# A change to a kernel

A Trainium2 kernel in raw Bass. Each change is traced through the code before it is run; then its result is given, and at the end why.

## The inputs

From the reference program:

~~~python
D_MODEL = 1024
BATCH = 1
SEQ = 512
DEPTH = 2
GRID_W = 64
N_MEM = 256
EPS = 1e-6
POOL_WIDTH = D_MODEL // 2
POOL_GROUPS = 4
POOL_GROUP_W = POOL_WIDTH // POOL_GROUPS
POOL_WINDOWS = (2, 4, 8, 16)
MLA_HEADS = 8
MLA_NOPE = 64
MLA_ROPE = 32
MLA_V = 64
MLA_QK = MLA_NOPE + MLA_ROPE
Q_LORA = D_MODEL // 4
KV_LORA = D_MODEL // 8
ROPE_THETA = 10000.0
Q_BLOCK = 128
W_IN_EVEN = POOL_WIDTH + Q_LORA + KV_LORA + MLA_ROPE
MIX_EVEN = POOL_WIDTH + MLA_HEADS * MLA_V
NA_HEADS = 16
NA_HEAD_DIM = 64
NA_KH = 8
NA_KW = 16
NA_WIDTH = NA_HEADS * NA_HEAD_DIM
MEM_HEADS = 4
MEM_HEAD_DIM = D_MODEL // MEM_HEADS
D_FF = 4 * D_MODEL
CTX_LEN = 256
N_RET_HEADS = 4
RET_HEAD_DIM = 128
N_GLA_HEADS = 4
GLA_KEY_DIM = 64
GLA_VAL_DIM = 128
GLA_GATE_RANK = 16
GLA_GATE_NORM = 16.0
D_FF_2 = 4 * D_MODEL
CHUNK = 64
ROPE_BASE = 10000.0
LN2 = 0.6931471805599453
RET_W = N_RET_HEADS * RET_HEAD_DIM
GLA_K = N_GLA_HEADS * GLA_KEY_DIM
GLA_V = N_GLA_HEADS * GLA_VAL_DIM
MIX_W = RET_W + GLA_V
def setup_inputs(seed=0):
    out = dict(first_inputs(seed))
    for name, value in second_inputs(seed + 1).items():
        if name != "x":
            out[name + "_2"] = value
    return out
def setup_inputs(seed=0):
    import zlib
    import numpy as np
    out = dict(_drawn_inputs(seed))
    spreads = {}
    factors = {'mix_norm_g': 4.163,
     'xattn_norm_g': 8.0,
     'mem_q_g': 8.0,
     'mem_tok_norm_g': 8.0,
     'mem_k_g': 8.0,
     'pool_scale': 4.696,
     'q_lora_g': 8.0,
     'kv_lora_g': 8.0,
     'mla_q_g': 8.0,
     'mla_k_g': 8.0,
     'na_q_g': 8.0,
     'na_k_g': 8.0,
     'na_rpb': 7.082,
     'ctx_2': 2.776,
     'norm1_g_2': 8.0,
     'gla_gate_b_2': 8.0,
     'gla_norm_g_2': 28.604,
     'norm2_g_2': 8.0,
     'final_g_2': 7.203}
    for name, (base, spread) in spreads.items():
        noise = np.random.default_rng([zlib.crc32(name.encode()), seed]).standard_normal(out[name].shape)
        drawn = base * np.exp(spread * noise) if base else spread * noise
        out[name] = jnp.asarray(drawn.astype(out[name].dtype))
    for name, factor in factors.items():
        out[name] = (out[name] * factor).astype(out[name].dtype)
    return out
~~~

## The kernel

This version passes the check below. Parts that the changes do not touch are left out, as marked.

~~~python
from contextlib import ExitStack
import concourse.bass as bass
import numpy as np
from concourse import mybir
F = mybir.dt.float32
R = mybir.dt.float32r
ALU = mybir.AluOpType
ACT = mybir.ActivationFunctionType
AX = mybir.AxisListType.X
EPS = 1e-6
S, C, D = 512, 256, 1024
NEG = -1.0e30
# ... lines 13 to 29 left out
class Engine:
    def __init__(self, sem):
        self.sem, self.n, self.queue, self.seen = sem, 0, [], {}
    def wait(self, *tokens):
        for t in tokens:
            if t is None:
                continue
            if isinstance(t, list):
                self.wait(*t)
                continue
            sem, value = t
            if self.seen.get(id(sem), 0) < value:
                self.seen[id(sem)] = value
                self.queue.append((None, sem, value))
    def __call__(self, fn, *tokens, inc=True):
        self.wait(*tokens)
        self.queue.append((fn, self.sem if inc else None, 1))
        if inc:
            self.n += 1
            return (self.sem, self.n)
        return None
    def last(self):
        return (self.sem, self.n)
    def emit(self, eng):
        for fn, sem, value in self.queue:
            if fn is None:
                eng.wait_ge(sem, value)
            else:
                ins = fn(eng)
                if sem is not None:
                    ins.then_inc(sem, value)
class Loader(Engine):
    def __init__(self):
        super().__init__(None)
        self.count = {}
    def load(self, sem, dst, src, *tokens):
        self.wait(*tokens)
        self.queue.append((lambda e, d=dst, s=src: e.dma_start(d, s), sem, 16))
        self.count[id(sem)] = self.count.get(id(sem), 0) + 16
        return (sem, self.count[id(sem)])
class Ring:
    def __init__(self, bufs):
        self.bufs, self.free, self.i = bufs, [[] for _ in bufs], -1
    def next(self):
        self.i = (self.i + 1) % len(self.bufs)
        return self.i, self.bufs[self.i], self.free[self.i]
def rows(ap):
    return ap.rearrange("(k p) n -> p k n", p=128)
MARKS = []
NPE = [0]
def program(nc, A, out):
    def mark(n):
        MARKS.append((n, sum(1 for q in pe.queue if q[0] is not None)))
# ... lines 83 to 94 stand in the diff
    def place(shape, dt=F, offset=None):
        names[0] += 1
        n = int(np.prod(shape[1:])) * 4
        if offset is None:
            offset, at[0] = at[0], at[0] + (n + 31) // 32 * 32
        assert offset + n <= end, (shape, offset, n, end)
        return nc.alloc_sbuf_tensor_at(f"t{names[0]}", shape, dt, offset=offset)
    class Area:
        def __init__(self, base):
            self.at = base
        def __call__(self, shape, dt=F):
            t = place(shape, dt, self.at)
            self.at += (int(np.prod(shape[1:])) * 4 + 31) // 32 * 32
            return t
    X = place([128, 8, S])
    Y = place([128, 4096])
    CX = Y[:, 0:2048].rearrange("p (k t) -> p k t", k=8)
    memK = Y[:, 0:2048].rearrange("p (k t) -> p k t", k=8)
    memV = Y[:, 2048:4096].rearrange("p (i n) -> p i n", i=2)
    STG = [place([128, 2048]) for _ in range(2)]
# ... lines 115 to 117 left out
    MOD = [place([128, 48, 2]) for _ in range(2)]
    GM = place([128, 4, 8])
    SC = place([128, 16, 2])
    SIL = place([128, 8, 2])
    LG = place([128, 48])
    SQ = Ring([place([128, S]) for _ in range(2)])
    RS = Ring([place([128, S]) for _ in range(2)])
    TMP = Ring([place([128, S]) for _ in range(2)])
    ST4 = Ring([place([128, 4]) for _ in range(8)])
    DYN = at[0]
# ... lines 128 to 133 stand in the diff
        o = COFF[name]
        w = dict(CSTS)[name] if cols is None else cols
        return CST[0:rows_, o:o + w]
# ... lines 137 to 145 stand in the diff
    def load(dst, src, *tokens, s=None, new=False):
        if new:
            groups[0] += 1
            misc["group"] = sem(f"s_load{groups[0]}")
        return sp.load(misc["group"] if s is None else s, dst, src, *tokens)
# ... lines 151 to 169 stand in the diff
                f1(j + 1)
            f2(j)
    q4 = [0, 256, 512, 768]
    p_cols("kv", A["w_mem_kv"], range(0, 2048, 256))
    for l in range(2):
# ... lines 175 to 177 left out
        else:
            p_cols("qkv", A["w_qkv_o"][0], range(0, 3072, 256))
# ... lines 180 to 186 stand in the diff
        p_cols("out", A["w_out_2"][l], q4)
        p_ff(A["w_mlp1_2"][l], A["w_mlp2_2"][l])
# ... lines 189 to 211 stand in the diff
                        w = slice(1024 * h, 1024 * h + 1024)
# ... lines 213 to 222 left out
                    return
# ... lines 224 to 248 stand in the diff
    def tr(o, i, *tokens, inc=False, n=128):
        return pe(lambda e: e.transpose(o, i, cst("ident", n, n)), *tokens, inc=inc)
    def a_fn(o, i, f, *tokens, **kw):
        return act(lambda e: e.activation(o, i, f, **kw), *tokens)
    def d_tt(o, a, b, op, *tokens):
        return dve(lambda e: e.tensor_tensor(o, a, b, op), *tokens)
    def d_ts(o, a, s1, s2, op0, op1, *tokens):
        return dve(lambda e: e.tensor_scalar(o, a, s1, s2, op0, op1), *tokens) if op1 is not None else \
            dve(lambda e: e.tensor_scalar(o, a, s1, None, op0), *tokens)
    def d_stt(o, a, s1, b, op0, op1, *tokens):
        return dve(lambda e: e.scalar_tensor_tensor(out=o, in0=a, scalar=s1, in1=b, op0=op0, op1=op1), *tokens)
    def d_cp(o, a, *tokens):
        return dve(lambda e: e.tensor_copy(o, a), *tokens)
    def split(hi, lo, src, *tokens):
        t = a_fn(hi, src, ACT.Copy, *tokens)
        u = d_tt(lo, src, hi.bitcast(F), ALU.subtract, t, *tokens)
        return [t, u]
# ... lines 266 to 275 stand in the diff
            i, sq, free = SQ.next()
            t = a_fn(sq[0:rows_, 0:n], s_, ACT.Square, free, tokens)
            last = j == len(srcs) - 1
# ... lines 279 to 307 stand in the diff
        pairs = [tiles[i:i + 2] for i in range(0, len(tiles), 2)]
        held = []
        for pr in pairs:
            base = 3 * setno[0]
            setno[0] ^= 1
            for mi, m in enumerate(pr):
# ... lines 314 to 316 left out
                for (t0, n) in segs:
                    if n == 512:
                        views.append((P[base + mi][:, :], t0, n, base + mi))
                    else:
# ... lines 321 to 338 stand in the diff
                    t = lastt
# ... lines 340 to 346 left out
            for bk in {b for b, _ in cf}:
# ... lines 348 to 354 stand in the diff
        for ti, i in enumerate(toks):
            bk = base + ti // 2
# ... lines 357 to 366 stand in the diff
        W.give(t)
        got, ends = {}, {}
        for (i, pv, t, bk) in held:
            ends[bk] = t
        for (i, pv, t, bk) in held:
            t = ends[bk]
            got.setdefault(bk, []).append(evac(i, pv, t, cb))
        for bk, l in got.items():
            bf[bk] = l
    tog = [0]
    def cp(o, i, *tokens, scale=None, who=None):
        tog[0] ^= 1
        if tog[0] if who is None else who:
            if scale is not None:
                return a_fn(o, i, ACT.Copy, *tokens, scale=scale)
            return a_fn(o, i, ACT.Copy, *tokens)
# ... lines 383 to 412 stand in the diff
                    x, tb, fr = TMP.next()
                    v = tb[:, 0:n]
                    u = a_fn(v, pv, ACT.Relu, t, fr)
                    rd.append(u)
# ... lines 417 to 432 stand in the diff
        for j in range(8):
# ... lines 434 to 443 stand in the diff
            nrm = []
# ... lines 445 to 485 left out
        def pv(h):
# ... lines 487 to 498 stand in the diff
            if h + 1 < nh:
                sc(h + 1)
            if h:
# ... lines 502 to 507 stand in the diff
        bf[bank] = [t1]
        res = []
        for s_, g, d_ in zip(srcs, gains, dsts):
            res.append(d_stt(d_, s_, g, r, ALU.mult, ALU.mult, t3, tok))
        RS.free[i] = [res[-1]]
        return res
    def rotate(x, n, perm, rows_, cos, sin, tok, bank=7):
# ... lines 515 to 518 left out
        t1 = d_tt(v, o, sin, ALU.mult, t, fr, tok)
        bf[bank] = [t1]
        t2 = d_tt(x, x, cos, ALU.mult, t)
        t3 = d_tt(x, x, v, ALU.add, t1, t2)
# ... lines 523 to 538 stand in the diff
    t_c = load(CST[:, :], A["cst"], new=True)
    t_c = load(VEC[:, :], A["vec"])
    W.pump(0)
    ar = Area(D1)
# ... lines 543 to 549 left out
    for e in (pe, act, dve):
        e.wait(t_x)
# ... lines 552 to 564 left out
    xt[0] = transpose_in(XIN, X[:, :, :])
# ... lines 566 to 568 left out
    t1 = d_ts(LG[:, 16:32], LG[:, 0:16], -1.0, 1.0, ALU.mult, ALU.add, t)
    t2 = a_fn(LG[:, 32:48], LG[:, 16:32], ACT.Ln, t1)
# ... lines 571 to 578 left out
    th = norm_to_hr(MT, C, S, lambda k: vec("mt_g", k), None, tm)
    memt = []
# ... lines 581 to 585 left out
        lin_block(HR, list(range(8)), [(S, C)], ev_k, 256, th, m0=2 * b)
# ... lines 587 to 591 left out
        lin_tok([4, 5], ev_v, th, b)
# ... lines 593 to 608 stand in the diff
        U = ar([128, S + 32])
        U2 = ar([128, S + 32])
        INV = ar([128, 4, S])
        PW = ar([128, 4, 128])
        WQ = ar([128, 2, 768])
        WKV = ar([128, 1024])
        tw = load(INV[:, :, :], A["poolinv"], new=True)
        tw = load(PW[:, :, :], A["pool_w"][0].rearrange("g c d -> c g d"))
        tw = load(WQ[:, :, :], rows(A["w_uq"][0]))
        tw = load(WKV[:, :], A["w_ukv"][0])
# ... lines 619 to 625 stand in the diff
                cp_ = d_cp(U[:, 16:16 + S], pv, t, busy[0])
                a, b = U, U2
                lo, hi = 8, 8 + S + 15
                t1 = d_tt(b[:, lo:hi], a[:, lo - 1:hi - 1], a[:, lo:hi], ALU.add, cp_)
# ... lines 630 to 638 left out
                t1 = d_tt(b[:, 16:16 + S], a[:, 16:16 + S], INV[:, m, :], ALU.mult, t1, tw)
                t1 = d_tt(b[:, 16:16 + S], b[:, 16:16 + S], pv, ALU.subtract, t1)
# ... lines 641 to 648 stand in the diff
                return [rd]
# ... lines 650 to 658 left out
        lin_block(HR, list(range(8)), lat, ev, 256, th, tiles=[(96, 6), (128, 7)])
        v = [CQ[:, 0, :], CQ[:, 1, :]]
# ... lines 661 to 673 stand in the diff
        tv = []
        for i in range(4):
            t = mm(P[i][:, :].rearrange("p (h n) -> p h n", n=64), CKV[:, 128 * i:128 * i + 128], WKVh[:, :, 64:128],
                   True, True, bf[i], inc=True)
            u = cp(V[:, i, :], P[i][:, :], t)
            bf[i] = [u]
            tv.append(u)
        qk = {}
        def prep(h):
            i, b, free = QK.next()
            q, k = b[:, 0, :], b[:, 1, :]
            for kk in range(2):
                t = mm(P[4][0:96, :], WQ[:, kk, 96 * h:96 * h + 96], CQ[:, kk, :], kk == 0, kk == 1,
                       bf[4] if kk == 0 else None, inc=kk == 1)
            t = a_fn(q, P[4][0:96, :], ACT.Copy, t, free)
            bf[4] = [t]
            t = head_norm([q], S, cst("ones", 96, 96), 1.0 / 96, 96, [vec("mlaq_g", 0, 1, 96)], [q], [t])
            tq_ = rotate(q, S, cst("perm96", 96, 96), 96, CS[:, :], SN[:, :], t + [tr_])
            t = mm(P[5][0:64, :], WKVh[:, h, 0:64], CKV[:, :], True, True, bf[5], inc=True)
            t = a_fn(k[0:64, :], P[5][0:64, :], ACT.Copy, t, free)
            bf[5] = [t]
            u = a_fn(k[64:96, :], KR[64:96, :], ACT.Copy, free)
            t = head_norm([k], S, cst("ones", 96, 96), 1.0 / 96, 96, [vec("mlak_g", 0, 1, 96)], [k], [t, u])
            tk_ = rotate(k, S, cst("perm96", 96, 96), 96, CS[:, :], SN[:, :], t + [tr_])
            qk[h] = (i, q, k, [tq_, tk_])
        def scores(h, qt):
            if h not in qk:
                prep(h)
# ... lines 702 to 713 stand in the diff
        def __call__(self, shape, dt=F):
# ... lines 715 to 727 stand in the diff
            tqk.append(u)
# ... lines 729 to 733 left out
        for b in range(4):
# ... lines 735 to 744 stand in the diff
        def biasof(h):
            if h not in bt:
                i, b, free = BT.next()
                g = A["bounce"]
                for half in range(2):
                    base = 128 + 64 * 465 * h + 15 - 31 * half
                    src = bass.AP(g.tensor, base, [[464, 64], [31, 16], [1, 64]])
                    t = load(b[64 * half:64 * half + 64, :, :], src, free, t_b, s=s_bias[i])
                m = cst("namask").rearrange("p (a k) -> p a k", a=1).broadcast_to([128, 16, 64])
                u = d_tt(b[:, :, :], b[:, :, :], m, ALU.add, t)
                bt[h] = (i, b, u)
# ... lines 756 to 763 stand in the diff
            return 64 * (h % 2), 64 * (h % 2) + 64
# ... lines 765 to 780 stand in the diff
            tqs.append(u)
# ... lines 782 to 784 left out
        tn = []
        for h in range(4):
# ... lines 787 to 802 stand in the diff
    n_rpb = 16 * 64 * 465
    t = load(A["bounce"][0:128].rearrange("(a n) -> a n", a=1), ZB[0:1, :], tz, s=s_bounce)
    t = load(A["bounce"][128 + n_rpb:256 + n_rpb].rearrange("(a n) -> a n", a=1), ZB[0:1, :], tz, s=s_bounce)
    for h in range(0, 16, 4):
        t = load(A["bounce"][128 + 29760 * h:128 + 29760 * (h + 4)].rearrange("(h c n) -> h c n", h=4, c=64),
                 bass.AP(A["na_rpb"].tensor, 465 * h, [[465, 4], [0, 64], [1, 465]]), s=s_bounce)
# ... lines 809 to 830 stand in the diff
        t_x = load(CIN[i][:, :], A["ctx_2"][0, 128 * i:128 * i + 128, :], new=i == 0)
    pe.wait(t_x)
    transpose_in(CIN, CX)
    barrier()
# ... lines 835 to 838 left out
        return t
# ... lines 840 to 854 stand in the diff
        K = ar([128, 4, T])
        V = ar([128, 6, 512])
        CT = ar([128, XR])
        DR = ar([128, XR])
        tq, tk = {}, {}
        segs_q = both if need_ctx else lat
# ... lines 861 to 875 left out
        def ev_v(dst, scale=None):
# ... lines 877 to 893 left out
        barrier()
        dve.wait(t_d)
# ... lines 896 to 951 left out
        barrier()
        mark('proj_gla')
        ar = Area(D1 + 4 * T * 4)
# ... lines 955 to 963 left out
        def ev_gqk(m, views, t):
# ... lines 965 to 970 left out
            return rd
# ... lines 972 to 986 stand in the diff
            lin_block(HR, list(range(8)), segs_q, ev_gate(MG, 0), 256, th, m0=2 * b)
        lin_block(HR, list(range(8)), both, ev_d, 256, th, tiles=[(128, 0)])
        dve(lambda e: e.memset(DT[32:33, :], 1.0))
        barrier()
        for e in (pe,):
            e.wait(t_up)
        mark('gla')
        a2 = AreaPair(Area(HRoff), HRoff + 49152, Area(rest))
        G = a2([128, 6, 256])
        QD = a2([128, 2, T])
        KI = a2([128, 2, T])
# ... lines 998 to 1002 left out
        for d in range(2):
# ... lines 1004 to 1109 left out
            barrier()
        for h in range(4):
            for (t0, n) in segs_q:
                v = O[:, h, t0:t0 + n]
                o, t2 = sumsq([v], cst("ones"), 6 + h % 2, 0, n, 128, [])
                i, r, t1, t3 = rstd(o, n, 1.0 / 128, 128, t2)
                bf[6 + h % 2] = [t1]
                t = d_stt(v, v, vec(f"gla_g{l}"), r, ALU.mult, ALU.mult, t3)
# ... lines 1118 to 1151 stand in the diff
            ev.append(u)
        t_o = load(out[0, 128 * i:128 * i + 128, :], OT[i][:, :], ev, s=s_out)
    sp.wait(t_o)
    assert W.takes == len(plan), (W.takes, len(plan))
    NPE[0] = sum(1 for q in pe.queue if q[0] is not None)
    with nc.Block() as block:
        @block.sync
        def _(e):
            sp.emit(e)
        @block.tensor
        def _(e):
            pe.emit(e)
        @block.scalar
        def _(e):
            act.emit(e)
# ... lines 1167 to 1176 stand in the diff
    i = np.arange(128)
# ... lines 1178 to 1198 left out
    c0 = np.clip(col - 8, 0, 48)
# ... lines 1200 to 1211 left out
    ar = (row[None, :] * fr[:, None]).astype(f4).astype(np.float64)
# ... lines 1213 to 1236 left out
    for n, src in two.items():
# ... lines 1238 to 1257 left out
def build(nc, arrays):
    A = {n: nc.dram_tensor(f"in_{n}", x.shape, F, kind="ExternalInput").ap() for n, x in arrays.items()}
    A["bounce"] = nc.dram_tensor("bounce", (16 * 64 * 465 + 256,), F).ap()
# ... lines 1261 to 1270 left out
~~~

## The check

Each version is built for the chip and then run in the instruction-level simulator with its race detector on. The run must end, and the outputs must be finite and agree with the reference within bounds. A version can fail by a data race, a semaphore race, a deadlock, NaN or inf, wrong values, a read of memory that it has not written, or a refusal by the build. The simulator fills memory that was never written with NaN and refuses most reads of bytes that still belong to an earlier tile. The race detector takes semaphore waits and drains, with what follows from them, as order. Queue order serves between TensorE's matmuls and transposes, except in the row-tile case below; on another engine it does not order a compute instruction's write after an earlier compute instruction's read, whatever the distance. It also counts as data races, when nothing orders them, two engines on one PSUM bank and 32-partition quadrant, reads included; two matmuls from different row tiles of one tiling mode into one bank and quadrant; and two Pool instructions in which different Q7 cores both read or both write the same 16 partitions, the cores being counted from each operand's start partition. A wait on an engine's compute instruction covers its earlier compute instructions. Most reads of SBUF or PSUM bytes last written under another tensor's name are refused, padding included.

## Change 1, to the kernel above

~~~diff
--- before.py
+++ after.py
@@ -83,12 +83,14 @@
     ctx = ExitStack()
     def sem(name):
         return ctx.enter_context(nc.semaphore(name))
-    s_pe, s_act, s_dve, s_pool = sem("s_pe"), sem("s_act"), sem("s_dve"), sem("s_pool")
+    s_pe, s_act, s_dve = sem("s_pe"), sem("s_act"), sem("s_dve")
     s_stg = [sem("s_stg0"), sem("s_stg1")]
     s_out = sem("s_out")
     s_bias = [sem("s_bias0"), sem("s_bias1")]
     s_bounce = sem("s_bounce")
-    pe, act, dve, pool, sp = Engine(s_pe), Engine(s_act), Engine(s_dve), Engine(s_pool), Loader()
+    s_ada = [sem("s_ada0"), sem("s_ada1")]
+    pe, act, dve = Engine(s_pe), Engine(s_act), Engine(s_dve)
+    sp, pl = Loader(), Loader()
     at = [16512]
     end = 229344
     names = [0]
@@ -128,6 +130,8 @@
     HRoff = DYN
     HR = place([128, 2, 8, S + C], R, DYN)
     D1 = DYN + 2 * 8 * (S + C) * 4
+    D1S = DYN + 2 * 8 * S * 4
+    print("DYN", DYN, "left", end - DYN)
     P = [ctx.enter_context(nc.psum_tensor(f"ps{i}", [128, 512], F)) for i in range(8)]
     bf = [[] for _ in range(8)]
     def cst(name, rows_=128, cols=None):
@@ -137,9 +141,10 @@
     def vec(name, i=0, n=1, rows_=128):
         o = VOFF[name] + i
         return VEC[0:rows_, o:o + n]
-    def barrier():
-        every = [e.last() for e in (pe, act, dve, pool) if e.n]
-        for e in (pe, act, dve, pool, sp):
+    cur = {"HR": HR}
+    def barrier(*engines):
+        every = [e.last() for e in (pe, act, dve) if e.n]
+        for e in engines or (pe, act, dve, sp, pl):
             e.wait(*every)
     misc = {}
     groups = [0]
@@ -151,19 +156,15 @@
     plan = []
     def p_cols(name, w, c0s):
         for c0 in c0s:
-            plan.append((rows(w)[:, :, c0:c0 + 256], 8, 256, False))
-    def p_ff(w1, w2, ada=None):
+            plan.append((rows(w)[:, :, c0:c0 + 256], 8, 256))
+    def p_ff(w1, w2):
         def one(lst):
             for b in lst:
                 plan.append(b)
-                if ada is not None and ada[1] < 24:
-                    c0 = 256 * ada[1]
-                    plan.append((rows(ada[0])[:, :, c0:c0 + 256], 8, 256, True))
-                    ada[1] += 1
         def f1(j):
-            one([(rows(w1)[:, :, 512 * j + 256 * b:512 * j + 256 * b + 256], 8, 256, False) for b in range(2)])
+            one([(rows(w1)[:, :, 512 * j + 256 * b:512 * j + 256 * b + 256], 8, 256) for b in range(2)])
         def f2(j):
-            one([(rows(w2)[:, 4 * j:4 * j + 4, 512 * b:512 * b + 512], 4, 512, False) for b in range(2)])
+            one([(rows(w2)[:, 4 * j:4 * j + 4, 512 * b:512 * b + 512], 4, 512) for b in range(2)])
         f1(0)
         for j in range(8):
             if j < 7:
@@ -180,7 +181,7 @@
             p_cols("out", A["w_out_o"][0], q4)
         p_cols("mq", A["w_mem_q"][l], q4)
         p_cols("mo", A["w_mem_o"][l], q4)
-        p_ff(A["w_ff1"][l], A["w_ff2"][l], [A["ada_w_2"][l], 0])
+        p_ff(A["w_ff1"][l], A["w_ff2"][l])
     for l in range(2):
         p_cols("ret", A["w_in_2"][l], range(0, 2048, 256))
         p_cols("gla", A["w_in_2"][l], [2048, 2304, 2560, 2816, 3072, 3328, 3360])
@@ -189,23 +190,22 @@
     class Stream:
         def __init__(self):
             self.dmas, self.convs, self.takes = 0, 0, 0
+            self.held = None
             self.landed, self.freed, self.ready = {}, {}, {}
-            self.split = [i for i, b in enumerate(plan) if not b[3]]
             self.done = {}
         def pump(self, limit):
             while True:
                 moved = False
                 i = self.dmas
                 if i < len(plan) and (i < 2 or i - 2 in self.freed):
-                    src, kc, n, _ = plan[i]
+                    src, kc, n = plan[i]
                     dst = STG[i % 2][:, 0:kc * n].rearrange("p (k n) -> p k n", k=kc)
                     self.landed[i] = sp.load(s_stg[i % 2], dst, src, self.freed.get(i - 2))
                     self.dmas += 1
                     moved = True
                 c = self.convs
-                if c < len(self.split) and c <= limit and self.split[c] in self.landed and (
-                        c < 2 or c - 2 in self.done):
-                    i = self.split[c]
+                if c < len(plan) and c <= limit and c in self.landed and (c < 2 or c - 2 in self.done):
+                    i = c
                     st, hl = STG[i % 2], HL[c % 2]
                     ready = []
                     for h in range(2):
@@ -224,25 +224,14 @@
         def take(self):
             i = self.takes
             self.takes += 1
-            c = self.split.index(i)
+            c = i
             self.pump(c + 1)
-            _, kc, n, _ = plan[i]
+            _, kc, n = plan[i]
             hl = HL[c % 2]
             self.cur = c
             return [hl[:, a, :].rearrange("p (k n) -> p k n", k=kc) for a in range(2)], self.ready[i]
         def give(self, token):
             self.done[self.cur] = token
-        def take_raw(self):
-            i = self.takes
-            self.takes += 1
-            assert plan[i][3]
-            self.raw = i
-            return STG[i % 2][:, :].rearrange("p (k n) -> p k n", k=8), self.landed[i]
-        def give_raw(self, token):
-            self.freed[self.raw] = token
-            self.pump(self.cur + 1)
-        def is_raw(self):
-            return self.takes < len(plan) and plan[self.takes][3]
     W = Stream()
     def mm(o, l, r, start, stop, *tokens, inc=False):
         return pe(lambda e: e.matmul(o, l, r, start=start, stop=stop, skip_group_check=True), *tokens, inc=inc)
@@ -266,10 +255,13 @@
     def rstd(ss, n, inv_n, rows_, tss):
         i, buf, free = RS.next()
         o = buf[0:rows_, 0:n]
-        t1 = d_ts(o, ss, inv_n, EPS, ALU.mult, ALU.add, tss, free)
-        t2 = a_fn(o, o, ACT.Sqrt, t1)
-        t3 = dve(lambda e: e.reciprocal(o, o), t2)
-        return i, o, t1, t3
+        t = d_ts(ss, ss, inv_n, EPS, ALU.mult, ALU.add, tss)
+        t = a_fn(o, ss, ACT.Ln, t, free)
+        t = a_fn(o, o, ACT.Exp, t, scale=-0.5)
+        t = d_stt(ss, o, -0.5, ss, ALU.mult, ALU.mult, t)
+        t = d_tt(ss, ss, o, ALU.mult, t)
+        t = d_stt(o, ss, 1.5, o, ALU.add, ALU.mult, t)
+        return i, o, t, t
     def sumsq(srcs, ones_, bank, off, n, rows_, tokens):
         o = P[bank][0:rows_, off:off + n]
         for j, s_ in enumerate(srcs):
@@ -279,29 +271,56 @@
             t = mm(o, ones_, sq[0:rows_, 0:n], j == 0, last, t, bf[bank] if j == 0 else None, inc=True)
             SQ.free[i] = [t]
         return o, t
-    def norm_to_hr(src, n, t0, gain, shift, tx, outs=None):
-        o, t = sumsq([src[:, k, :] for k in range(8)], cst("ones"), 6, 0, n, 128, tx)
+    def norm_to_hr(src, n, t0, gain, shift, tx, outs=None, ss=None, th=None):
+        hr = cur["HR"]
+        if ss is None:
+            bk = 6
+            o, t = sumsq([src[:, k, :] for k in range(8)], cst("ones"), bk, 0, n, 128, tx)
+        else:
+            bk, o, t = ss
         i, r, t1, t3 = rstd(o, n, 1.0 / D, 128, t)
-        bf[6] = [t1]
-        done = []
+        bf[bk] = [t1]
+        th = [[] for _ in range(8)] if th is None else th
         for k in range(8):
             if outs is not None:
                 t = d_stt(outs[:, k, :], src[:, k, :], gain(k), r, ALU.mult, ALU.mult, t3)
-                done.append(t)
+                th[k].append(t)
                 continue
             j, tb, free = TMP.next()
             v = tb[:, 0:n]
-            t = d_stt(v, src[:, k, :], gain(k), r, ALU.mult, ALU.mult, t3, free)
+            t = d_stt(v, src[:, k, :], gain(k), r, ALU.mult, ALU.mult, t3, free, tx)
+            last = t
             if shift is not None:
                 t = d_ts(v, v, shift(k), None, ALU.add, None, t)
-            u = split(HR[:, 0, k, t0:t0 + n], HR[:, 1, k, t0:t0 + n], v, t)
+            u = split(hr[:, 0, k, t0:t0 + n], hr[:, 1, k, t0:t0 + n], v, t)
             TMP.free[j] = u
-            done += u
-        RS.free[i] = [done[-1], t]
-        return done
+            th[k] += u
+        RS.free[i] = [t if outs is not None else last]
+        return th
+    pending, gathered = [], {}
+    def gather(seg, src, n, tok):
+        ring = (SQ, TMP)[seg]
+        i, b, free = ring.next()
+        t = a_fn(b[:, 0:n], src, ACT.Square, tok, free)
+        ring.free[i] = [t]
+        pending.append((seg, b[:, 0:n], n, ring, i, t))
+    def flush_gathered():
+        for (seg, v, n, ring, i, t) in pending:
+            k, _ = gathered.get(seg, (0, None))
+            t = mm(P[6 + seg][:, 0:n], cst("ones"), v, k == 0, k == 7, t, bf[6 + seg] if k == 0 else None, inc=True)
+            ring.free[i] = [t]
+            gathered[seg] = (k + 1, t)
+        pending.clear()
+    def taken(seg):
+        flush_gathered()
+        k, t = gathered.pop(seg)
+        assert k == 8
+        return 6 + seg, P[6 + seg][:, 0:(S, C)[seg]], t
     setno = [0]
-    def lin_block(xr, kcs, segs, evac, ncols, th, tiles=None, m0=0):
-        wv, tw = W.take()
+    def lin_block(xr, kcs, segs, evac, ncols, th, tiles=None, m0=0, keep=False):
+        wv, tw = W.held or W.take()
+        if keep:
+            W.held = (wv, tw)
         tiles = list(range(ncols // 128)) if tiles is None else tiles
         kc = len(kcs)
         lastt = None
@@ -321,18 +340,20 @@
                         views.append((P[base + 2][:, 256 * mi:256 * mi + 256], t0, n, base + 2))
                 first = True
                 for kk in range(kc):
+                    pe.wait(th[kcs[kk]])
                     for (a, b) in ((0, 0), (0, 1), (1, 0)):
                         lastk = kk == kc - 1 and (a, b) == (1, 0)
                         for vi, (pv, t0, n, bk) in enumerate(views):
                             t = mm(pv, wv[a][:, kk, c0:c0 + 128], xr[:, b, kcs[kk], t0:t0 + n],
-                                   first, lastk, tw if first else None, th if first else None,
+                                   first, lastk, tw if first else None,
                                    bf[bk] if first and (n == 512 or mi == 0) else None,
                                    inc=lastk and vi == len(views) - 1)
                         first = False
                 lastt = t
                 held.append((m, views, t))
-            if pr is pairs[-1]:
+            if pr is pairs[-1] and not keep:
                 W.give(lastt)
+            flush_gathered()
             cf = []
             for (m, views, t) in held:
                 if len(segs) > 1 or segs[0][1] != 512:
@@ -348,7 +369,8 @@
                 bf[bk] = [rt for b, rt in cf if b == bk]
             held = []
     def lin_tok(toks, evac, th, cb):
-        wv, tw = W.take()
+        wv, tw = W.held or W.take()
+        W.held = None
         base = 3 * setno[0]
         setno[0] ^= 1
         held = []
@@ -357,10 +379,11 @@
             pv = P[bk][:, 256 * (ti % 2):256 * (ti % 2) + 256]
             first = True
             for kk in range(8):
+                pe.wait(th[kk])
                 for (a, b) in ((0, 0), (0, 1), (1, 0)):
                     lastk = kk == 7 and (a, b) == (1, 0)
-                    t = mm(pv, HR[:, b, kk, 128 * i:128 * i + 128], wv[a][:, kk, :], first, lastk,
-                           tw if first else None, th if first else None,
+                    t = mm(pv, cur["HR"][:, b, kk, 128 * i:128 * i + 128], wv[a][:, kk, :], first, lastk,
+                           tw if first else None,
                            bf[bk] if first and ti % 2 == 0 else None, inc=lastk)
                     first = False
             held.append((i, pv, t, bk))
@@ -383,30 +406,45 @@
         if scale is not None:
             return d_ts(o, i, scale, None, ALU.mult, None, *tokens)
         return d_cp(o, i, *tokens)
-    def ada_step(l, b):
-        wv, tw = W.take_raw()
-        for m in range(2):
-            o = P[7][:, 2 * m:2 * m + 2]
-            for kk in range(8):
-                t = mm(o, wv[:, kk, 128 * m:128 * m + 128], SIL[:, kk, :], kk == 0, kk == 7,
-                       tw, misc["sil"], bf[7] if kk == 0 and m == 0 else None, inc=kk == 7)
-        W.give_raw(t)
-        for m in range(2):
-            k = 2 * b + m
-            u = d_ts(MOD[l][:, k, :], P[7][:, 2 * m:2 * m + 2], vec(f"ada_b{l}", k), None, ALU.add, None, t)
-        bf[7] = [u]
+    class Modulation:
+        def __init__(self, l, bufs):
+            self.l, self.bufs, self.at, self.landed, self.freed = l, bufs, 0, {}, {}
+            self.load(0)
+            self.load(1)
+        def load(self, b):
+            if b < 24:
+                dst = self.bufs[b % 2][:, :].rearrange("p (k n) -> p k n", k=8)
+                self.landed[b] = pl.load(s_ada[b % 2], dst, rows(A["ada_w_2"][self.l])[:, :, 256 * b:256 * b + 256],
+                                         self.freed.get(b - 2))
+        def step(self):
+            b, l = self.at, self.l
+            if b == 24:
+                return
+            self.at += 1
+            wv = self.bufs[b % 2][:, :].rearrange("p (k n) -> p k n", k=8)
+            for m in range(2):
+                o = P[7][:, 2 * m:2 * m + 2]
+                for kk in range(8):
+                    t = mm(o, wv[:, kk, 128 * m:128 * m + 128], SIL[:, kk, :], kk == 0, kk == 7,
+                           self.landed[b], misc["sil"], bf[7] if kk == 0 and m == 0 else None, inc=kk == 7)
+            self.freed[b] = t
+            self.load(b + 2)
+            for m in range(2):
+                k = 2 * b + m
+                u = d_ts(MOD[l][:, k, :], P[7][:, 2 * m:2 * m + 2], vec(f"ada_b{l}", k), None, ALU.add, None, t)
+            bf[7] = [u]
     def feed_forward(segs, th, upd, ada=None):
-        ar = Area(D1)
-        HID = Ring([ar([128, 2, 4, S + C], R) for _ in range(2)])
+        T = S + C if ada is None else S
+        ar = Area(DYN + 2 * 8 * T * 4)
+        HID = Ring([ar([128, 2, 4, T], R) for _ in range(2)])
         slots = {}
-        cnt = [0]
+        mod = None if ada is None else Modulation(ada, [ar([128, 2048]) for _ in range(2)])
         def raws():
-            while W.is_raw():
-                ada_step(ada, cnt[0])
-                cnt[0] += 1
+            if mod is not None:
+                mod.step()
         def f1(j):
             i, hid, free = HID.next()
-            done = []
+            done = [[] for _ in range(4)]
             def evac(m, views, t):
                 rd = []
                 for (pv, t0, n) in views:
@@ -417,16 +455,16 @@
                     u = d_tt(v, v, v, ALU.mult, u)
                     w = split(hid[:, 0, m, t0:t0 + n], hid[:, 1, m, t0:t0 + n], v, u, free)
                     TMP.free[x] = w
-                    done.extend(w)
+                    done[m] += w
                 return rd
             for b in range(2):
-                lin_block(HR, list(range(8)), segs, evac, 256, th, m0=2 * b)
+                lin_block(cur["HR"], list(range(8)), segs, evac, 256, th, m0=2 * b)
                 raws()
             slots[j] = (i, hid, done)
         def f2(j):
             i, hid, done = slots[j]
             for b in range(2):
-                lin_block(hid, list(range(4)), segs, upd, 512, done, m0=4 * b)
+                lin_block(hid, list(range(4)), segs, upd(j == 7), 512, done, m0=4 * b)
                 HID.free[i] = [pe.last()]
                 raws()
         f1(0)
@@ -434,10 +472,9 @@
             if j < 7:
                 f1(j + 1)
             f2(j)
-    def softmax_attention(nh, nk, ar, scores, scale, bias, vw, vm, done_in, outp):
+    def softmax_attention(nh, nk, SB, PT, scores, scale, bias, vw, vm, done_in, outp):
         kts = nk // 128
-        SB = Ring([ar([128, 4, nk]) for _ in range(2)])
-        PT = Ring([ar([128, kts, S]) for _ in range(2)])
+        th = [[] for _ in range(8)]
         hs, hp = {}, {}
         def sc(h):
             si, sb, sfree = SB.next()
@@ -487,12 +524,13 @@
             pi, ptb, ev = hp[h]
             for m in range(vm):
                 bk = 6 + (h + m) % 2
-                r0, r1, dst = outp(h, m)
+                r0, r1, dst, k = outp(h, m)
                 for kt in range(kts):
                     t = mm(P[bk][r0:r1, :], vw(h, kt, m), ptb[:, kt, :], kt == 0, kt == kts - 1, ev[kt],
                            bf[bk] if kt == 0 else None, inc=kt == kts - 1)
-                u = a_fn(dst, P[bk][r0:r1, :], ACT.Copy, t)
-                bf[bk] = [u]
+                u = out_split(dst, k, r0, r1, P[bk][r0:r1, :], t)
+                bf[bk] = u
+                th[k] += u
                 PT.free[pi] = [t]
         sc(0)
         for h in range(nh):
@@ -502,6 +540,7 @@
                 pv(h - 1)
             tp(h)
         pv(nh - 1)
+        return th
     def head_norm(srcs, n, ones_, inv_n, rows_, gains, dsts, tok, bank=6):
         o, t = sumsq(srcs, ones_, bank, 0, n, rows_, tok)
         i, r, t1, t3 = rstd(o, n, inv_n, rows_, t)
@@ -523,16 +562,21 @@
         TMP.free[j] = [t3]
         return t3
     def add_x(segs_dst, scale=None):
-        def evac(m, views, t):
-            rd = []
-            for si, (pv, t0, n) in enumerate(views):
-                dst = segs_dst[si][:, m, :]
-                if scale is None:
-                    rd.append(d_tt(dst, pv, dst, ALU.add, t, xt[0]))
-                else:
-                    rd.append(d_stt(dst, pv, scale(m, si), dst, ALU.mult, ALU.add, t, xt[0]))
-            return rd
-        return evac
+        def update(last):
+            def evac(m, views, t):
+                rd = []
+                for si, (pv, t0, n) in enumerate(views):
+                    dst = segs_dst[si][:, m, :]
+                    if scale is None:
+                        u = d_tt(dst, pv, dst, ALU.add, t, xt[0])
+                    else:
+                        u = d_stt(dst, pv, scale(m, si), dst, ALU.mult, ALU.add, t, xt[0])
+                    if last:
+                        gather(si, dst, n, u)
+                    rd.append(u)
+                return rd
+            return evac
+        return update
     xt = [None]
     lat = [(0, S)]
     both = [(0, S), (S, C)]
@@ -593,16 +637,12 @@
     for h in range(4):
         v = [memK[:, 2 * h + j, :] for j in range(2)]
         memt += head_norm(v, C, cst("ones"), 1.0 / 256, 128, [vec("mk_g", 0), vec("mk_g", 1)], v, memt[:8])
-    def split_m(m, n, t0, tok):
-        res = []
-        for k in range(8):
-            res += split(HR[:, 0, k, t0:t0 + n], HR[:, 1, k, t0:t0 + n], m[:, k, t0:t0 + n], tok)
-        return res
     def pool_and_mla():
+        barrier()
+        HR = cur["HR"]
         th = norm_to_hr(X, S, 0, lambda k: vec("mix_g0", k), None, xt[0])
-        barrier()
-        ar = Area(D1)
-        M = ar([128, 8, S])
+        ar = Area(D1S)
+        M = ar([128, 2, 8, S], R)
         CQ = ar([128, 2, S])
         CKV = ar([128, S])
         KR = ar([128, S])
@@ -619,7 +659,7 @@
         z = dve(lambda e: e.memset(U[:, :], 0.0))
         z = dve(lambda e: e.memset(U2[:, :], 0.0))
         busy = [z]
-        got = {}
+        got, mt = {}, {}
         def ev(m, views, t):
             pv = views[0][0]
             if m < 4:
@@ -641,8 +681,10 @@
                 rd = t1
                 o = P[7][:, :]
                 t2 = mm(o, PW[:, m, :], b[:, 16:16 + S], True, True, t1, tw, bf[7], inc=True)
-                t3 = d_ts(M[:, m, :], o, vec("pool_s", m), None, ALU.mult, None, t2)
+                t3 = a_fn(M[:, 0, m, :], o, ACT.Copy, t2, scale=vec("pool_s", m))
+                t3 = d_stt(M[:, 1, m, :], o, vec("pool_s", m), M[:, 0, m, :].bitcast(F), ALU.mult, ALU.subtract, t3)
                 bf[7] = [t3]
+                mt[m] = [t3]
                 z1 = dve(lambda e: e.memset(U[:, :], 0.0), t3)
                 z1 = dve(lambda e: e.memset(U2[:, :], 0.0), z1)
                 busy[0] = z1
@@ -661,13 +703,14 @@
         tq = head_norm(v, S, cst("ones"), 1.0 / 256, 128, [vec("ql_g", 0), vec("ql_g", 1)], v, [got[4], got[5]])
         v = [CKV[:, :]]
         tkv = head_norm(v, S, cst("ones"), 1.0 / 128, 128, [vec("kvl_g", 0)], v, [got[6]])
-        barrier()
-        a2 = Area(HRoff)
-        V = a2([128, 4, 512])
+        barrier(act, dve, sp)
+        a2, a3 = Area(HRoff), Area(D1S + 2 * 16384 + 8192)
         CS = a2([96, S])
         SN = a2([96, S])
-        a3 = Area(D1 + 20480 + 2048 + 2048)
-        QK = Ring([a3([96, 2, S]) for _ in range(2)])
+        SB = Ring([a2([128, 4, S]) for _ in range(2)])
+        V = a3([128, 4, 512])
+        QK = Ring([a2([96, 2, S]), a3([96, 2, S])])
+        PT = Ring([a2([128, 4, S]), ar([128, 4, S])])
         WKVh = WKV[:, :].rearrange("p (h n) -> p h n", n=128)
         tr_ = load(CS[:, :], A["cos96"], new=True)
         tr_ = load(SN[:, :], A["sin96"])
@@ -702,12 +745,11 @@
             i, q, k, t = qk[h]
             QK.free[i] = [(s_pe, pe.n + 4 - qt)]
             return [(q[:, 128 * qt:128 * qt + 128], k[:, :])]
-        softmax_attention(8, 512, a3 if False else AreaPair(a2, HRoff + 49152, a3), scores, 96 ** -0.5, None,
-                          lambda h, kt, m: V[:, kt, 64 * h:64 * h + 64], 1,
-                          lambda h: (prep(h) if h not in qk else None, tv + qk[h][3])[1],
-                          lambda h, m: (64 * (h % 2), 64 * (h % 2) + 64, M[64 * (h % 2):64 * (h % 2) + 64, 4 + h // 2, :]))
-        barrier()
-        return split_m(M, S, 0, None)
+        t2 = softmax_attention(8, 512, SB, PT, scores, 96 ** -0.5, None,
+                               lambda h, kt, m: V[:, kt, 64 * h:64 * h + 64], 1,
+                               lambda h: (prep(h) if h not in qk else None, tv + qk[h][3])[1],
+                               lambda h, m: (64 * (h % 2), 64 * (h % 2) + 64, M, 4 + h // 2))
+        return M, [mt[k] if k < 4 else t2[k] for k in range(8)]
     class AreaPair:
         def __init__(self, a, top, b):
             self.a, self.top, self.b = a, top, b
@@ -715,13 +757,15 @@
             n = int(np.prod(shape[1:])) * 4
             return self.a(shape, dt) if self.a.at + n <= self.top else self.b(shape, dt)
     def neighbourhood():
-        th = norm_to_hr(X, S, 0, lambda k: vec("mix_g1", k), None, xt[0])
         barrier()
-        ar = Area(D1)
+        HR = cur["HR"]
+        th = norm_to_hr(X, S, 0, lambda k: vec("mix_g1", k), None, xt[0], ss=taken(0))
+        ar = Area(D1S)
+        M = place([128, 2, 8, S], R, ar.at)
         Q = ar([128, 8, S])
         K = ar([128, 8, S])
         V = ar([128, 4, D])
-        tqk = []
+        tqk, nt = [], [[] for _ in range(8)]
         def ev(m, views, t):
             dst = (Q if m < 8 else K)[:, m % 8, :]
             u = cp(dst, views[0][0], t)
@@ -735,10 +779,12 @@
             lin_tok(list(range(4)), evv, th, b)
         for m in range(16):
             v = [(Q if m < 8 else K)[:, m % 8, :]]
-            head_norm(v, S, cst("blk64"), 1.0 / 64, 128, [vec("naq_g" if m < 8 else "nak_g")], v, [tqk[m]],
-                      bank=6 + m % 2)
-        barrier()
-        a2 = Area(HRoff)
+            nt[m % 8] += head_norm(v, S, cst("blk64"), 1.0 / 64, 128, [vec("naq_g" if m < 8 else "nak_g")], v,
+                                   [tqk[m]], bank=6 + m % 2)
+        barrier(act, dve, sp)
+        a2 = AreaPair(Area(HRoff), HRoff + 32768, ar)
+        SB = Ring([a2([128, 4, S]) for _ in range(2)])
+        PT = Ring([a2([128, 4, S]) for _ in range(2)])
         BT = Ring([a2([128, 16, 64]) for _ in range(2)])
         t_b = [misc["bounce"]]
         bt = {}
@@ -756,8 +802,6 @@
             return bt[h]
         def bias(h, qt):
             i, b, u = biasof(h)
-            if qt == 0 and h + 1 < 16:
-                biasof(h + 1) if h + 1 not in bt and False else None
             BT.free[i] = [(s_dve, dve.n + 1)]
             return b[:, 7 - 2 * qt:15 - 2 * qt, :], u
         def hp(h):
@@ -765,16 +809,18 @@
         def scores(h, qt):
             a, b = hp(h)
             return [(Q[a:b, h // 2, 128 * qt:128 * qt + 128], K[a:b, h // 2, :])]
-        softmax_attention(16, 512, AreaPair(a2, HRoff + 49152, Area(ar.at)), scores, 0.125, bias,
-                          lambda h, kt, m: V[:, kt, 64 * h:64 * h + 64], 1, lambda h: None,
-                          lambda h, m: (*hp(h), Q[hp(h)[0]:hp(h)[1], h // 2, :]))
+        t2 = softmax_attention(16, 512, SB, PT, scores, 0.125, bias,
+                               lambda h, kt, m: V[:, kt, 64 * h:64 * h + 64], 1, lambda h: nt[h // 2],
+                               lambda h, m: (*hp(h), M, h // 2))
+        return M, t2
+    def mem_attention(l):
         barrier()
-        return split_m(Q, S, 0, None)
-    def mem_attention(l):
-        th = norm_to_hr(X, S, 0, lambda k: vec(f"xat_g{l}", k), None, xt[0])
-        barrier()
-        ar = Area(D1)
+        HR = cur["HR"]
+        th = norm_to_hr(X, S, 0, lambda k: vec(f"xat_g{l}", k), None, xt[0], ss=taken(0))
+        ar = Area(D1S)
         Q = ar([128, 8, S])
+        SB = Ring([ar([128, 4, 256]) for _ in range(2)])
+        PT = Ring([ar([128, 2, S]) for _ in range(2)])
         tqs = []
         def ev(m, views, t):
             u = cp(Q[:, m, :], views[0][0], t)
@@ -787,16 +833,19 @@
             v = [Q[:, 2 * h + j, :] for j in range(2)]
             tn.append(head_norm(v, S, cst("ones"), 1.0 / 256, 128, [vec(f"mq_g{l}", 0), vec(f"mq_g{l}", 1)], v,
                                 tqs[2 * h:2 * h + 2], bank=6 + h % 2))
-        softmax_attention(4, 256, ar, lambda h, qt: [(Q[:, 2 * h + j, 128 * qt:128 * qt + 128], memK[:, 2 * h + j, :])
-                                                     for j in range(2)],
-                          1.0 / 16, None, lambda h, kt, m: memV[:, kt, 256 * h + 128 * m:256 * h + 128 * m + 128], 2,
-                          lambda h: [tn[h], memt], lambda h, m: (0, 128, Q[:, 2 * h + m, :]))
-        barrier()
-        return split_m(Q, S, 0, None)
-    def project_out(segs, th, evac):
+        t2 = softmax_attention(4, 256, SB, PT,
+                               lambda h, qt: [(Q[:, 2 * h + j, 128 * qt:128 * qt + 128], memK[:, 2 * h + j, :])
+                                              for j in range(2)],
+                               1.0 / 16, None, lambda h, kt, m: memV[:, kt, 256 * h + 128 * m:256 * h + 128 * m + 128],
+                               2, lambda h: [tn[h], memt], lambda h, m: (0, 128, HR, 2 * h + m))
+        return HR, t2
+    def project_out(xr, segs, th, upd):
         for b in range(4):
-            lin_block(HR, list(range(8)), segs, evac, 256, th, m0=2 * b)
+            lin_block(xr, list(range(8)), segs, upd(True), 256, th, m0=2 * b)
         xt[0] = [dve.last()]
+    def out_split(dst, k, r0, r1, src, tok):
+        t = a_fn(dst[r0:r1, 0, k, 0:S], src, ACT.Copy, tok)
+        return [t, d_tt(dst[r0:r1, 1, k, 0:S], src, dst[r0:r1, 0, k, 0:S].bitcast(F), ALU.subtract, t)]
     ZB = place([128, 128], F, D1 + 60000)
     barrier()
     tz = dve(lambda e: e.memset(ZB[0:1, :], 0.0))
@@ -809,22 +858,24 @@
     misc["bounce"] = t
     for e in (dve, pe, act):
         e.wait(t)
+    cur["HR"] = place([128, 2, 8, S], R, DYN)
     for l in range(2):
         mark(f'mix{l}')
-        th = pool_and_mla() if l == 0 else neighbourhood()
+        xr, th = pool_and_mla() if l == 0 else neighbourhood()
         mark('out')
-        project_out(lat, th, add_x([X]))
+        project_out(xr, lat, th, add_x([X]))
         mark('mem')
-        th = mem_attention(l)
+        xr, th = mem_attention(l)
         mark('memout')
-        project_out(lat, th, add_x([X]))
+        project_out(xr, lat, th, add_x([X]))
         mark('ff')
-        th = norm_to_hr(X, S, 0, lambda k: vec(f"ff_g{l}", k), None, xt[0])
         barrier()
+        th = norm_to_hr(X, S, 0, lambda k: vec(f"ff_g{l}", k), None, xt[0], ss=taken(0))
         feed_forward(lat, th, add_x([X]), ada=l)
         xt[0] = [dve.last()]
-        barrier()
     mark('ctxin')
+    barrier()
+    cur["HR"] = HR
     ar = Area(D1)
     CIN = [ar([128, D]) for _ in range(2)]
     for i in range(2):
@@ -840,15 +891,17 @@
     def norm_mod(l, which, norm, ctx_too):
         t = modulation(l, which, norm)
         o = 24 * which
-        th = norm_to_hr(X, S, 0, lambda k: GM[:, 0, k:k + 1], lambda k: MOD[l][:, o + k, 0:1], [t, xt[0]])
+        th = norm_to_hr(X, S, 0, lambda k: GM[:, 0, k:k + 1], lambda k: MOD[l][:, o + k, 0:1], [t, xt[0]],
+                        ss=taken(0))
         if ctx_too:
-            th += norm_to_hr(CX, C, S, lambda k: GM[:, 1, k:k + 1], lambda k: MOD[l][:, o + k, 1:2], [t, xt[0]])
+            norm_to_hr(CX, C, S, lambda k: GM[:, 1, k:k + 1], lambda k: MOD[l][:, o + k, 1:2], [t, xt[0]],
+                       ss=taken(1) if 1 in gathered else None, th=th)
         return th
     def hybrid(l, need_ctx):
         T = S + C
         mark('B2proj_ret')
+        barrier()
         th = norm_mod(l, 0, f"n1_g{l}", True)
-        barrier()
         ar = Area(D1)
         MR = ar([128, 4, T])
         Q = ar([128, 4, T])
@@ -972,15 +1025,8 @@
         def ev_d(m, views, t):
             return [a_fn(DT[0:32, t0:t0 + n], pv[96:128, :], ACT.Copy, t) for (pv, t0, n) in views]
         lin_block(HR, list(range(8)), segs_q, ev_gqk, 256, th, m0=0)
-        wv, tw = W.take()
-        hold = W.cur
-        W_take, W_give = W.take, W.give
-        W.take = lambda: (wv, tw)
-        W.give = lambda tok_: None
-        lin_block(HR, list(range(8)), both, ev_gqk, 256, th, m0=2)
-        W.give = W_give
+        lin_block(HR, list(range(8)), both, ev_gqk, 256, th, m0=2, keep=True)
         lin_tok(list(range(6)), ev_v(KT), th, 0)
-        W.take = W_take
         for b in range(2):
             lin_tok(list(range(6)), ev_v(GV), th, b)
         for b in range(2):
@@ -1118,34 +1164,34 @@
                 RS.free[i] = [t]
                 t = d_tt(MG[:, h, t0:t0 + n], v, MG[:, h, t0:t0 + n], ALU.mult, t)
         barrier()
-        th = []
+        th = [[] for _ in range(8)]
         for k in range(8):
             src = (MR if k < 4 else MG)[:, k % 4, :]
             for (t0, n) in segs_q:
-                th += split(HR[:, 0, k, t0:t0 + n], HR[:, 1, k, t0:t0 + n], src[:, t0:t0 + n])
+                th[k] += split(HR[:, 0, k, t0:t0 + n], HR[:, 1, k, t0:t0 + n], src[:, t0:t0 + n])
         mark('B2out')
         sd = [X[:, :, :], CX]
-        project_out(segs_q, th, add_x(sd, lambda m, si: MOD[l][:, 16 + m, si:si + 1]))
+        project_out(HR, segs_q, th, add_x(sd, lambda m, si: MOD[l][:, 16 + m, si:si + 1]))
         mark('B2ff')
+        barrier()
         th = norm_mod(l, 1, f"n2_g{l}", need_ctx)
-        barrier()
         feed_forward(segs_q, th, add_x(sd, lambda m, si: MOD[l][:, 40 + m, si:si + 1]))
         xt[0] = [dve.last()]
-        barrier()
     hybrid(0, True)
     hybrid(1, False)
     mark('last')
+    barrier()
     ar = Area(D1)
     XN = ar([128, 8, S])
     OT = [ar([128, D]) for _ in range(4)]
-    tn = norm_to_hr(X, S, 0, lambda k: vec("fin_g", k), None, xt[0], outs=XN)
+    tn = norm_to_hr(X, S, 0, lambda k: vec("fin_g", k), None, xt[0], outs=XN, ss=taken(0))
     for i in range(4):
         ev = []
         for half in range(2):
             bk = 2 * (i % 2) + half
             for k in range(4):
                 kk = 4 * half + k
-                t = tr(P[bk][:, 128 * k:128 * k + 128], XN[:, kk, 128 * i:128 * i + 128], tn,
+                t = tr(P[bk][:, 128 * k:128 * k + 128], XN[:, kk, 128 * i:128 * i + 128], tn[kk],
                        bf[bk] if k == 0 else None, inc=k == 3)
             u = cp(OT[i][:, 512 * half:512 * half + 512], P[bk][:, :], t)
             bf[bk] = [u]
@@ -1167,10 +1213,9 @@
         @block.vector
         def _(e):
             dve.emit(e)
-        if pool.n:
-            @block.gpsimd
-            def _(e):
-                pool.emit(e)
+        @block.gpsimd
+        def _(e):
+            pl.emit(e)
     ctx.close()
 def constants():
     f4 = np.float32
~~~

### Trace

1. The diff, hunk by hunk.
- Semaphores: `s_pool` and the `pool` engine go; `s_ada` and a second Loader `pl` on gpsimd come.
- `D1S = DYN + 32768`; `cur["HR"]` selects the HR tensor.
- `barrier(*engines)` can restrict which engines wait.
- Plan and Stream lose the raw ada blocks; `W.held` is added.
- `rstd`: Sqrt and reciprocal become Ln, Exp and one Newton step, using the PSUM operand `ss` in place.
- `norm_to_hr` returns eight lists. `gather`, `flush_gathered` and `taken` put sums of squares in banks 6 and 7.
- `lin_block` and `lin_tok` wait per k chunk, and `lin_block` gains `keep`.
- `Modulation` loads ada weights through `pl`, with bank 7.
- `feed_forward`, attention output (`out_split`) and `add_x` are reshaped.
- `pool_and_mla`: M holds hi/lo, new areas, `barrier(act, dve, sp)`.
- `neighbourhood`: M is placed over Q and K, with the same partial barrier. `mem_attention` writes into HR.
- Main loop, hybrid and the last norm: barriers move ahead of the norms; `keep=True` replaces the patched take.

2. Is the new `rstd` right and legal? With s the mean square plus eps and o = exp(-0.5 ln s), DVE forms ss = -0.5·o·s, then ss·o, then (ss + 1.5)·o. That is Newton for s^-1/2. Every PSUM write is fp32, with at most one PSUM tensor input. The ACT read of `ss` waits for the DVE write, and the next DVE write waits for Exp. It returns the last token as t1, so `bf[6]` covers the bank. Closed.

3. Can `gather` overwrite a square before PE reads it? `project_out` has 256 columns, one pair per block: m = 0, 1 take SQ slots 0 and 1 and stay pending. Block 2 calls `flush_gathered()` before its evacuations, which sets `ring.free[i] = [t]` to the matmul token; then m = 2, 3 reuse both slots. In the last f2 the 512 columns give two pairs, flushed the same way. Segment 1 uses TMP, with two slots and two squares per pair. The final pair, m = 6, 7, is flushed inside `taken`, where k reaches 8. At ctxin two squares stay pending across `transpose_in` and `modulation`, whose bodies are left out; nothing printed there touches SQ or bank 6.

4. Do banks 6 and 7 clash? `lin_block` bases are 0 and 3, so it uses banks 0 to 5. `Modulation` runs only with one segment, whose sums sit in bank 6, while it writes 7. Its matmuls wait for `bf[7]`, and its load b+2 waits for `freed[b]`. The DMA semaphore alternates by parity, and load b+2 is issued only after load b was consumed, so counts stay clean.

5. Do the pool areas fit one another? From D1S: M 32768, CQ 4096, CKV 2048, KR 2048. So a3 starts at D1S + 40960, at U. U, U2, INV and PW total 2176 + 2176 + 8192 + 2048 = 14592; V 8192 plus QK 4096 is 12288, short of WQ. a2 holds CS 2048, SN 2048, SB 16384, QK 4096, PT 8192 = 32768, exactly up to D1S. The second PT follows WKV. No live tensor is overlapped.

6. Neighbourhood places M on the 32768 bytes of Q and K. `out_split` for head h writes hi over its own rows of Q[:, h // 2] and lo over the same rows of K. Those rows were read by head h's scores, whose results precede pv(h) through softmax and transposes. Head h+1 uses other rows or another chunk. Both halves are written under M's name before `project_out`. Closed.

7. `barrier(act, dve, sp)` leaves PE without a wait. Which PE reads relied on it? In neighbourhood the scores get `nt[h // 2]`. For V, pv waits on `ev[kt]`, tokens of work issued after act and dve waited for every engine's last instruction. That order is transitive, so neighbourhood holds.

8. In `pool_and_mla` the text before the barrier is `tkv = head_norm(v, ..., [vec("kvl_g", 0)], v, [got[6]])`, with v = CKV. Its writer is the closing `d_stt(d_, s_, g, r, ...)` on DVE, which overwrites CKV in place. The next PE instruction is `mm(P[i][:, :]..., CKV[:, 128 * i:128 * i + 128], WKVh[:, :, 64:128], True, True, bf[i], inc=True)`. Is there a token for that DVE write? `tkv` is not passed. `bf[0]` to `bf[3]` hold evacuations from blocks before the head norms. The lines between are areas and two `sp` loads, none a PE wait.

9. Could an earlier PE wait cover it by transitivity? PE's latest waits are in `sumsq` for CKV: the ACT square, and `bf[6]` from the CQ norm, which reaches only that norm's rstd. CKV's own `sumsq` matmul must finish before its rstd and `d_stt`, so nothing PE has waited for can include the `d_stt`. In numbers: if CKV's rstd ends at DVE count n, the write is n+1, while PE has seen only values below n. For i = 0, 1, 2, 3 the waits stay on old `bf` tokens, so all four matmuls read CKV unordered with the write. The engines run independently and order needs a semaphore, as the Trainium skill's architecture page says. In the old code the full barrier made PE wait for `dve.last()`.

10. Is the weight side of that matmul covered? The PW matmul waited `tw`, whose final value includes the WKV load, so WKV is landed. In `prep(0)`, the CQ matmul waits only `bf[4]`; CQ's last `d_stt` is also later than the CQ rstd token. Its order is likewise not given by `bf[6]`. PE would in practice wait behind CKV's square, but ACT's token there does not reach CQ's last `d_stt`, so CQ is also suspect.

11. Remaining places: `keep=True` stores the held block, and `lin_tok` takes it, clears it and gives it back; `W.cur` stays the same in between. HR in hybrid is the wide one, restored after a barrier. These close on the printed lines.

12. Weighing: steps 8 and 9 give an access pair that no semaphore orders on any schedule, early in layer 0. PE may well read unnormalised CKV, giving wrong values too, but the detector should report the DVE write against the PE read first. The forecast is a data race on CKV.

Verdict before the run: it fails with a data race (chance of passing: 4 in 100).

### Result

The version failed with a data race.

~~~text
RaceCondition: Single-core race (core 0)
READ(t40_88) without proper synchronization with prior op WRITE(t40_88) which is DVE instruction #162, but this READ is only synchronized with DVE instructions through #161.
Prior Instruction I-23511 : DVE TensorScalarPtr wait:S[s_dve]>=161 out=[dt.float32@t40_88_set:[[1024, 128], [1, 512]]] in=[dt.float32@t40_88_set:[[1024, 128], [1, 512]], dt.float32@t8_56_set+66:[[243, 128], [1, 1]], dt.float32@t17_65_set:[[512, 128], [1, 512]]] op0=AluOpType.mult reverse0=False op1=AluOpType.mult reverse1=False apply_transpose=False is_tensor_scalar_addr=False is_scalar_tensor_tensor=True is_tensor_tensor_scan=False negate_second_output=False  update:S[s_dve]++1
Current Instruction I-1778 :  PE Matmult out=[dt.float32@ps4_set:[[512, 96], [1, 512]]] in=[dt.float32@t40_88_set:[[1024, 128], [1, 512]], dt.float32@t47_95_set:[[1536, 128], [1, 96]]] start_tensor_calc=True stop_tensor_calc=False tile_size=(128, 128) tile_position=(0, 0) 
~~~

## Trying a fix

Step 10 suspected this: t40_88 is CQ, #162 is its first normalising DVE write, and the PE read into ps4 in `prep(0)` knows DVE only through #161. The repair tried here carries `tq` there, and `tkv` to the CKV reads of steps 8 and 9. PE's partial barrier stays.

~~~diff
--- before.py
+++ after.py
@@ -718,5 +718,5 @@
         for i in range(4):
             t = mm(P[i][:, :].rearrange("p (h n) -> p h n", n=64), CKV[:, 128 * i:128 * i + 128], WKVh[:, :, 64:128],
-                   True, True, bf[i], inc=True)
+                   True, True, tkv, bf[i], inc=True)
             u = cp(V[:, i, :], P[i][:, :], t)
             bf[i] = [u]
@@ -728,5 +728,5 @@
             for kk in range(2):
                 t = mm(P[4][0:96, :], WQ[:, kk, 96 * h:96 * h + 96], CQ[:, kk, :], kk == 0, kk == 1,
-                       bf[4] if kk == 0 else None, inc=kk == 1)
+                       tq, bf[4] if kk == 0 else None, inc=kk == 1)
             t = a_fn(q, P[4][0:96, :], ACT.Copy, t, free)
             bf[4] = [t]
~~~

`tq` holds both CQ writes and `tkv` the CKV write, so every PE read of either follows its last DVE write; the K matmul follows the V matmuls in PE's queue. No space or semaphore count changes, and both tokens precede these matmuls, so no cycle arises. The remaining risk is a later fault that this race hid, such as the sums left in bank 6 across the left-out `transpose_in`. Chance of passing: 77 in 100.

The patched version passed the check.

The pass confirms that ordering PE behind the two norms clears the report, and no second fault showed; the patched version was not run on a chip. It cures the fault and keeps PE out of the partial barrier. `tkv` emits the one new wait. By then `Engine.wait` has seen a later DVE count than `tq` holds, so that hunk emits nothing and was not tested alone. The forecast's bank 6 risk rested on left-out lines.

## Why change 1 failed

The rule comes from the Trainium skill's architecture page: the engines run in parallel and synchronise only through semaphores. Before the change the full `barrier()` made PE wait for `dve.last()`, which covered both in-place norms. On the kept lines a token of the `rstd` covers the statistic, not the `d_stt` after it. A chip would be harmed too: PE can read CQ or CKV before normalisation finishes.

The trace in hindsight. Steps 8 to 10 decided it, and step 10 found the reported pair. Step 12 is false in "the detector should report the DVE write against the PE read first" with "a data race on CKV": the message names CQ. Likely the V matmuls ran before CKV's `d_stt`, so that write was not yet there to be reported; that order is not shown by any run. The sums in step 5 recount correctly (14592, 12288, 32768). Steps 3 and 4 rested partly on left-out lines; the pass is consistent with them.

To carry over. When a full barrier is narrowed to some engines, list each later access on an omitted engine and check that a wait, its own or one reached through other waits, orders it after the last conflicting access: the last write for a read (in PSUM also another engine's reads in the same bank and 32-partition quadrant), and earlier reads as well for a write. Queue order can stand in only between instructions of one engine, and only where it serves. A token of the statistic before an in-place write does not cover that write.
